# Weight loads moved from the sync queue to the Pool queue, issued as single packets after the first x block lands

A Trainium2 kernel in Tile, reviewed for correctness before it was run.

## The reference

~~~python
import numpy as np
def setup_inputs():
    batch, m, k, n = 16, 512, 1024, 768
    return {
        "x": np.random.randn(batch, m, k).astype(np.float32),
        "weight": np.random.randn(k, n).astype(np.float32),
        "scale": np.float32(0.1),
        "add_value": np.random.randn(batch, m, n).astype(np.float32),
    }
def reference(x: np.ndarray, weight: np.ndarray, scale: float,
              add_value: np.ndarray) -> np.ndarray:
    return (scale * np.matmul(x, weight) + add_value).astype(np.float32)
import numpy as _np_drawn
_drawn = setup_inputs
def setup_inputs():
    _np_drawn.random.seed(67363958)
    return _drawn()
~~~

## The kernel before

This version passed the check below.

~~~python
import dataclasses
from contextlib import ExitStack
import concourse.bass as bass
import concourse.tile as tile
from concourse import mybir
from concourse._compat import with_exitstack
P = 128
G = 8
R = 16
X_SLOTS = 16
A_SLOTS = 32
CUT = 512
MM_BUFS = 4
XT_TILES = 4
VA_BUFS = 2
MOVE = 4
AHEAD = 4
HALF_BLOCK, PAST, SYNC_AT = 64, 4, 4
STREAM = [
    ("w", 0, 4), ("w", 4, 4), ("a", 0, 8),
    ("x", 8, 8), ("a", 8, 8), ("x", 16, 8), ("a", 16, 16), ("x", 24, 8),
    ("x", 32, 8), ("a+", 16, 16), ("o", 0, 8), ("o", 9, 6), ("a", 32, 8), ("x", 40, 8),
    ("a", 40, 8), ("x", 48, 8), ("o", 16, 8), ("o", 24, 8), ("a", 48, 8), ("x", 56, 4),
    ("x", 60, 4), ("a", 56, 8), ("o", 32, 16), ("o", 48, 12),
    ("o", 60, 4),
]
FIRST, ENDING = (0, 8), 48
PAIR, TURN_AT = slice(8, 16, 7), 2
BY_POOL = [(122, 6), (0, 98), (98, 24)]
@with_exitstack
def tile_matmul_scale_add_kernel(
    ctx: ExitStack,
    tc: tile.TileContext,
    x: bass.AP,
    weight: bass.AP,
    scale: float,
    add_value: bass.AP,
    out: bass.AP,
):
    nc = tc.nc
    bf16 = mybir.dt.bfloat16
    fp32 = mybir.dt.float32
    x_f = x.flatten_outer_dims()
    add_f = add_value.flatten_outer_dims()
    out_f = out.flatten_outer_dims()
    M, K = x_f.shape
    _, N = weight.shape
    T = M // P
    KC = K // (2 * P)
    KJ = 2 * KC
    x_v = x_f.rearrange("(g p t) k -> p g t k", p=P, t=R)
    add_v = add_f.rearrange("(g p t) n -> p g t n", p=P, t=R)
    out_v = out_f.rearrange("(g p t) n -> p g t n", p=P, t=R)
    w_v = weight.rearrange("(c p r) n -> p c (r n)", p=P, r=2)
    def rows(view, s, n):
        assert s // R == (s + n - 1) // R
        return view[:, s // R, s % R:s % R + n, :]
    psum = ctx.enter_context(
        tc.tile_pool(name="psum", bufs=1, space=bass.MemoryType.PSUM))
    xs = nc.alloc_sbuf_tensor("xs", [P, X_SLOTS, K], fp32).ap()
    const = ctx.enter_context(tc.tile_pool(name="const", bufs=1))
    ao = const.tile([P, A_SLOTS, N], fp32, name="ao")
    w_bf = const.tile([P, KJ, N], bf16, name="w_bf")
    va = [const.tile([P, MOVE * KC, 4, 64], bf16, name=f"va{i}") for i in range(VA_BUFS)]
    xt = const.tile([P, XT_TILES, KC, P], fp32, name="xt")
    mm = psum.tile([P, MM_BUFS, 1024], fp32, name="mm")
    end_sem = nc.alloc_semaphore("ending")
    w_sem = [tc.alloc_semaphore(f"w{i}") for i in range(2)]
    x_sem = [tc.alloc_semaphore(f"x{i}") for i in range(X_SLOTS // MOVE)]
    a_sem = tc.alloc_semaphore("a")
    o_sem = [tc.alloc_semaphore(f"o{i}") for i in range(2)]
    aside_sem = tc.alloc_semaphore("aside")
    by_act, by_pool, pool_go, turned, casts, done, made = (
        tc.alloc_semaphore(name)
        for name in ("by_act", "by_pool", "pool_go", "turned", "casts", "done", "made"))
    TURNED = MOVE * VA_BUFS
    MADE = TURNED + 2 + MM_BUFS - 2
    W_AT = A_SLOTS - KJ
    def slot(t):
        return t % A_SLOTS
    def store_pair(eng, p, n):
        assert PAIR.stop <= R and PAIR.stop <= A_SLOTS
        eng.dma_start(out_v[p:p + n, 0, PAIR, :], ao[p:p + n, PAIR, :]).then_inc(aside_sem, 16)
    def sync_engine(eng):
        groups, stores, known = 0, [], {}
        def need(sem, value):
            if known.get(sem, 0) < value:
                eng.wait_ge(sem, value)
                known[sem] = value
        for at, (op, s, n) in enumerate(STREAM):
            if at == SYNC_AT:
                eng.addr_align(HALF_BLOCK, offset=PAST, max_nops=0)
            last = s + n - 1
            if op == "w":
                dst = ao[:, W_AT + s:W_AT + s + n, :].rearrange("p (c r) n -> p c (r n)", r=2)
                move, sem = eng.dma_start(dst, w_v[:, s // 2:(s + n) // 2, :]), w_sem[s // 4]
            elif op == "x":
                k = s % X_SLOTS
                if last >= X_SLOTS:
                    moved = 8 * (last + 1 - X_SLOTS) // MOVE
                    need(by_act, moved)
                    need(by_pool, moved)
                move = eng.dma_start(xs[:, k:k + n, :], rows(x_v, s, n))
                sem = x_sem[k // MOVE]
            elif op == "a":
                if groups:
                    need(a_sem, 16 * groups)
                if last == A_SLOTS - 1:
                    need(casts, KJ)
                if s <= PAIR.start + A_SLOTS <= last:
                    need(aside_sem, 16 * len(BY_POOL))
                if s >= A_SLOTS:
                    i = next(j for j, (a, b) in enumerate(stores) if a <= last - 1 - A_SLOTS < a + b)
                    need(o_sem[i % 2], 16 * (i // 2 + 1))
                move = eng.dma_start(ao[:, slot(s):slot(s) + n, :], rows(add_v, s, n))
                sem = a_sem
                groups += 1
            elif op == "a+":
                need(a_sem, 16 * groups)
                eng.sem_inc(a_sem, 16 * (n // G - 1))
                groups += n // G - 1
                continue
            else:
                i = len(stores)
                if i > 1:
                    need(o_sem[i % 2], 16 * (i // 2))
                need(made, MADE + last + 1)
                move = eng.dma_start(rows(out_v, s, n), ao[:, slot(s):slot(s) + n, :])
                sem = o_sem[i % 2] if s < ENDING else end_sem
                stores.append((s, n))
            move.then_inc(sem, 16)
            if op == "x" and n == 2 * MOVE:
                eng.sem_inc(x_sem[k // MOVE + 1], 16)
    def mover(eng, copy, parity, count, go=None, first=0, turns=T // X_SLOTS):
        if go is None:
            eng.preload_act_table(mybir.ActivationFunctionType.Copy)
        with eng.Fori(16 * (first + 1), 16 * (first + turns) + 1, 16) as i:
            for q in range(X_SLOTS // MOVE):
                eng.wait_ge(x_sem[q], i)
                eng.wait_ge(turned, i + (4 * q - 12) if q < 3 else i)
                if go is not None:
                    eng.sem_inc(go, 1)
                k = MOVE * q
                src = xs[:, k:k + MOVE, :].rearrange("p i (c b k) -> p (i c) b k", b=4, k=64)
                for a in (parity, parity + 2):
                    for b in range(4):
                        copy(va[q % VA_BUFS][32 * b:32 * b + 32, :, a, :],
                             src[32 * a:32 * a + 32, :, b, :]).then_inc(count, 1)
    def vector_engine(eng):
        ao_g = ao.rearrange("p (g t) n -> p g t n", t=G)
        def cast_w(s, n):
            eng.wait_ge(w_sem[s // 4], 16)
            eng.tensor_copy(w_bf[:, s:s + n, :], ao[:, W_AT + s:W_AT + s + n, :]).then_inc(casts, n)
        def turn(move, half, moves=None):
            if half == 0:
                eng.wait_ge(by_act, moves)
                eng.wait_ge(by_pool, moves)
            q = 2 * half * KC
            eng.transpose(
                xt[:, 2 * half:2 * half + 2, :, :].rearrange("p i c m -> p (i c m)"),
                va[move % VA_BUFS][:, q:q + 2 * KC, :, :].bitcast(fp32).rearrange("p c a k -> p (c a k)"),
            ).then_inc(turned, 2)
        def finish(pair, at, products):
            eng.wait_ge(done, products)
            a = ao_g[:, at, 2 * pair:2 * pair + 2, :]
            q = 2 * (pair % 2)
            eng.scalar_tensor_tensor(
                a, mm[:, q:q + 2, 0:N], float(scale), a,
                op0=mybir.AluOpType.mult, op1=mybir.AluOpType.add).then_inc(made, 2)
        def group(i, at, last):
            eng.wait_ge(a_sem, i)
            for p in range(4):
                finish(p, at, i + (4 * p - 12) if p < 3 else i)
                if p < 2 or not last:
                    turn(1 if p < 2 else 0, p % 2, i + 8 if p == 2 else i)
        cast_w(0, 4)
        cast_w(4, 4)
        turn(0, 0, 8)
        turn(0, 1)
        with eng.Fori(16, 2 * T, 16) as i:
            group(i, bass.ds((i // 16 + A_SLOTS // G - 1) % (A_SLOTS // G), 1), False)
        s = slot(T - G) // G
        group(2 * T, slice(s, s + 1), True)
    def product(eng, acc, x_j, w_j, j):
        eng.ldweights(x_j, tile_position=(0, 0))
        for n0, n1 in ((0, CUT), (CUT, N)):
            m = eng.add_instruction(mybir.InstMatmult(
                start_tensor_calc=(j == 0), stop_tensor_calc=(j == KJ - 1),
                tile_size=(P, P), tile_position=(0, 0), ldweights=False,
                name=nc.get_next_instruction_name(), engine=eng.engine,
                ins=[eng.lower_ap(w_j[:, n0:n1]), eng.lower_ap(x_j, for_matmul_weights=True)],
                outs=[eng.lower_ap(acc[:, n0:n1])]))
        return m
    def tensor_engine(eng):
        eng.sem_inc(x_sem[1], 16)
        eng.sem_inc(turned, TURNED)
        eng.sem_inc(made, MADE)
        eng.wait_ge(casts, KJ)
        with eng.Fori(TURNED + 2, TURNED + 2 + T, XT_TILES) as i:
            for q in range(XT_TILES):
                if q % 2 == 0:
                    eng.wait_ge(turned, i + q if q else i)
                    eng.wait_ge(made, i + q if q else i)
                for j in range(KJ):
                    x2 = xt[:, q, j // 2, :].bitcast(bf16).rearrange("p (m r) -> p r m", r=2)
                    m = product(eng, mm[:, q, :], x2[:, j % 2, :], w_bf[:, j, :], j)
                if q % 2:
                    m.then_inc(done, 4)
    for eng in (nc.scalar, nc.vector):
        eng.addr_align(HALF_BLOCK, offset=PAST, max_nops=0)
    s, n = FIRST
    place = dataclasses.replace(xs[:, s:s + n, :], dep_tracking_offset=P * X_SLOTS * K)
    first = nc.sync.dma_start(place, rows(x_v, s, n))
    first.then_inc(x_sem[0], 16)
    tc.no_tile_sem_insts.add(first.ins.name)
    with tc.tile_critical(no_gpsimd_drain=True):
        sync_engine(nc.sync)
        mover(nc.scalar, nc.scalar.copy, 0, by_act)
        mover(nc.gpsimd, nc.gpsimd.tensor_copy, 1, by_pool, pool_go, 0, TURN_AT)
        nc.gpsimd.wait_ge(made, MADE + PAIR.stop)
        for p, n in BY_POOL:
            store_pair(nc.gpsimd, p, n)
        nc.gpsimd.addr_align(HALF_BLOCK, offset=PAST, max_nops=0)
        mover(nc.gpsimd, nc.gpsimd.tensor_copy, 1, by_pool, pool_go, TURN_AT, T // X_SLOTS - TURN_AT)
        vector_engine(nc.vector)
        tensor_engine(nc.tensor)
    ctx.close()
    tc.close()
    tc.compile()
    ending = 16 * sum(op == "o" and s >= ENDING for op, s, n in STREAM)
    nc.sync.wait_ge(end_sem, ending).then_inc(end_sem, -ending)
_INS = ['x', 'weight', 'scale', 'add_value']
_OUTS = [((16, 512, 768), 'float32')]
_NUMBERS = {'scale': 0.10000000149011612}
def kernel(**inputs):
    import numpy as _np
    import concourse.bacc as _bacc
    import concourse.tile as _tile
    from concourse import mybir as _mybir
    from concourse.bass_utils import run_bass_kernel_spmd as _run
    nc = _bacc.Bacc("TRN2", target_bir_lowering=False, num_devices=1)
    arrays, args = {}, []
    for name in _INS:
        if name in _NUMBERS:
            args.append(_NUMBERS[name])
            continue
        a = _np.ascontiguousarray(inputs[name])
        if a.dtype.kind in "iu":
            a = a.astype(_np.int64)
        arrays[f"in_{name}_dram"] = a
        args.append(nc.dram_tensor(f"in_{name}_dram", a.shape, _mybir.dt.from_np(a.dtype), kind="ExternalInput").ap())
    for i, (shape, dtype) in enumerate(_OUTS):
        dt = _mybir.dt.from_np(_np.dtype(dtype))
        args.append(nc.dram_tensor(f"out_{i}_dram", shape, dt, kind="ExternalOutput").ap())
    with _tile.TileContext(nc) as tc:
        tile_matmul_scale_add_kernel(tc, *args)
    r = _run(nc, [arrays], core_ids=[0])
    got = tuple(r.results[0][f"out_{i}_dram"] for i in range(len(_OUTS)))
    return got[0]
~~~

## The change

The two weight loads leave the sync engine's stream and are issued by GpSimd through a new `load_weight` helper with `single_packet=True`. GpSimd first waits for the first x block, so the weight traffic does not compete with the load that the movers need first. The sync queue can then start at once on `add_value` and the second x block. `SYNC_AT` drops from 4 to 2 so that the address alignment stays in front of the same stream entry.

~~~diff
--- before.py
+++ after.py
@@ -14,11 +14,11 @@
 XT_TILES = 4
 VA_BUFS = 2
 MOVE = 4
 AHEAD = 4
-HALF_BLOCK, PAST, SYNC_AT = 64, 4, 4
+HALF_BLOCK, PAST, SYNC_AT = 64, 4, 2
 STREAM = [
-    ("w", 0, 4), ("w", 4, 4), ("a", 0, 8),
+    ("a", 0, 8),
     ("x", 8, 8), ("a", 8, 8), ("x", 16, 8), ("a", 16, 16), ("x", 24, 8),
     ("x", 32, 8), ("a+", 16, 16), ("o", 0, 8), ("o", 9, 6), ("a", 32, 8), ("x", 40, 8),
     ("a", 40, 8), ("x", 48, 8), ("o", 16, 8), ("o", 24, 8), ("a", 48, 8), ("x", 56, 4),
     ("x", 60, 4), ("a", 56, 8), ("o", 32, 16), ("o", 48, 12),
@@ -80,8 +80,12 @@
         return t % A_SLOTS
     def store_pair(eng, p, n):
         assert PAIR.stop <= R and PAIR.stop <= A_SLOTS
         eng.dma_start(out_v[p:p + n, 0, PAIR, :], ao[p:p + n, PAIR, :]).then_inc(aside_sem, 16)
+    def load_weight(eng):
+        for s in (0, 4):
+            dst = ao[:, W_AT + s:W_AT + s + 4, :].rearrange("p (c r) n -> p c (r n)", r=2)
+            eng.dma_start(dst, w_v[:, s // 2:s // 2 + 2, :], single_packet=True).then_inc(w_sem[s // 4], 16)
     def sync_engine(eng):
         groups, stores, known = 0, [], {}
         def need(sem, value):
             if known.get(sem, 0) < value:
@@ -90,12 +94,9 @@
         for at, (op, s, n) in enumerate(STREAM):
             if at == SYNC_AT:
                 eng.addr_align(HALF_BLOCK, offset=PAST, max_nops=0)
             last = s + n - 1
-            if op == "w":
-                dst = ao[:, W_AT + s:W_AT + s + n, :].rearrange("p (c r) n -> p c (r n)", r=2)
-                move, sem = eng.dma_start(dst, w_v[:, s // 2:(s + n) // 2, :]), w_sem[s // 4]
-            elif op == "x":
+            if op == "x":
                 k = s % X_SLOTS
                 if last >= X_SLOTS:
                     moved = 8 * (last + 1 - X_SLOTS) // MOVE
                     need(by_act, moved)
@@ -215,8 +216,10 @@
     tc.no_tile_sem_insts.add(first.ins.name)
     with tc.tile_critical(no_gpsimd_drain=True):
         sync_engine(nc.sync)
         mover(nc.scalar, nc.scalar.copy, 0, by_act)
+        nc.gpsimd.wait_ge(x_sem[0], 16)
+        load_weight(nc.gpsimd)
         mover(nc.gpsimd, nc.gpsimd.tensor_copy, 1, by_pool, pool_go, 0, TURN_AT)
         nc.gpsimd.wait_ge(made, MADE + PAIR.stop)
         for p, n in BY_POOL:
             store_pair(nc.gpsimd, p, n)
~~~

## The check

The check is the build for the chip, then a run in the instruction-level simulator with its race detector on. The run must end, and the outputs must be finite and agree with the reference within bounds. The ways it can end:

A. it passes
B. a data race: two accesses to the same memory (SBUF, PSUM or DRAM) that nothing orders
C. a semaphore race: a wait that different increments can meet, or an increment or clear that is not ordered with a wait and can change what the wait sees
D. deadlock or hang: instructions wait on each other for ever, whether the build finds the cycle, the simulator stops, or the run times out
E. NaN or inf turns up in an output or on the way
F. wrong values: finite, but they differ from the reference by more than the check allows
G. a read of memory that was never written or still holds another tile's data, or an access out of bounds
H. the build refuses the kernel: no space, an operand or instruction that the hardware rules do not allow, or a check of the builder such as low-precision accumulation
I. the chip stops the program with an error

## The review, before the run

**Weight staging in `ao` slots 24..31 (`W_AT = 32 - 8`).** The new writer is GpSimd's two DMAs. The reader is `cast_w`, which waits `w_sem[s // 4]` for 16. Each `w_sem` receives exactly one DMA increment of 16, so no wait can be met by half of each load. The next writer of these slots is `("a", 16, 16)` on sync. Its `last` is 31, so `if last == A_SLOTS - 1: need(casts, KJ)` still holds it until both casts are done (4 + 4 = 8). The chain DMA, `w_sem`, Vector, `casts`, sync does not depend on which queue issued the weights. `("a", 0, 8)` and `("a", 8, 8)` touch slots 0..15 only.

**Order lost on the sync queue.** The removed `"w"` branch called no `need()` and did not change `groups`, `stores` or `known`. Every later wait value on sync is therefore the same. Removing two entries shifts indices by two, and `SYNC_AT = 2` still names `("a", 8, 8)`.

**The new wait `nc.gpsimd.wait_ge(x_sem[0], 16)`.** The first increment of `x_sem[0]` is the `first` DMA, +16. The next comes from `("x", 16, 8)`, which needs `by_act` and `by_pool` at 8·(24−16)/4 = 16. `by_pool` grows only in the mover, behind this wait, so only `first` can satisfy it. The mover's own first wait uses the same semaphore and value. The early `sem_inc(x_sem[1], 16)` on TensorE is unchanged and still covered by waiting on `x_sem[0]` first.

**Deadlock.** GpSimd waits on a DMA that sync issues before the critical section, with no condition. It issues the weights and then enters the mover. Moves 0 and 1 need `turned` at 4 and 8, which TensorE's initial `TURNED = 8` meets. Both movers therefore reach 16 without Vector, and sync passes `("x", 16, 8)`. Move 2 needs `turned` at 12, which needs `turn(0, 0, 8)` and `turn(0, 1)`, which follow the casts, which need only the weights. Sync's `casts` wait has the same source. No cycle closes. The later part of the stream waits for the same values as before.

**Indices and layout.** For s = 0 and 4, `w_v[:, s // 2:s // 2 + 2, :]` is c = 0..1 and 2..3. The destination is the same rearranged `[128, 2, 1536]` view as before, and W row `c*256 + 2p + r` still matches the transposed x. Dtypes are fp32 on both sides, so no cast is involved.

**Software descriptor path.** The kernel already issues `store_pair` from GpSimd inside the same critical section, so the queue and `no_gpsimd_drain=True` are proven. Each weight DMA is 128 × 2 runs of 6144 bytes over 16 engines: 16 data descriptors per engine plus a completion. The Trainium skill's page "DMA: Bandwidth & Descriptors" gives a packet ceiling of 64 descriptors and calls 4096 bytes only preferable. One packet here is about 96 KiB, which is long but under the descriptor ceiling. That ring use is also small.

**Uninitialised reads and numerics.** TensorE waits `casts` at 8 before its first product, and the casts wait for the loads, so no unwritten weight is read. Arithmetic and accumulation order are unchanged.

**Space.** No allocation changes: 64 + 96 + 12 + 16 + 8 = 196 KiB per partition, as before.

**Least trusted place.** `single_packet=True` on a plain `dma_start` from GpSimd is used nowhere else in the kernel. If the builder rejects that keyword, or its packet size, the failure would be a build refusal. The counts above give no reason for one. A second, smaller doubt is the shifted instruction addresses in front of `addr_align(..., max_nops=0)`, which affect placement and no data.

Chances: A 0.87, B 0.02, C 0.02, D 0.03, E 0.005, F 0.01, G 0.01, H 0.03, I 0.005.

Forecast: A.

## The result

The version passed the check. It also gave the right result on a Trainium2 chip.

## An earlier try

An earlier version of this change failed with a semaphore race:

~~~text
SemaphoreRace: Pool (I-192) waits for semaphore $103 x0 >= 1, which can be met part-way through SP (I-69) (incremented it to 16): on hardware the wait may pass before all of it has landed.
~~~

From that version to this one:

~~~diff
--- before.py
+++ after.py
@@ -217,7 +217,7 @@
     with tc.tile_critical(no_gpsimd_drain=True):
         sync_engine(nc.sync)
         mover(nc.scalar, nc.scalar.copy, 0, by_act)
-        nc.gpsimd.wait_ge(x_sem[0], 1)
+        nc.gpsimd.wait_ge(x_sem[0], 16)
         load_weight(nc.gpsimd)
         mover(nc.gpsimd, nc.gpsimd.tensor_copy, 1, by_pool, pool_go, 0, TURN_AT)
         nc.gpsimd.wait_ge(made, MADE + PAIR.stop)
~~~

## Which parts matter

Each of these was run through the same check:

- the change without its part at lines 94 to 97 (from `if op == "w":`) of the kernel before: passed the check
- the change without its part at lines 219 to 219 (from `mover(nc.gpsimd, nc.gpsimd.tensor_copy, 1, by_pool, pool_go, 0, TURN_A`) of the kernel before: deadlocked ("DeadlockException: Deadlock detected! / simulate(): machine quiescent with 13 timeline(s) still parked — deadlock: /   core 0 I-171: parked on SemWait { wait: SyncWait { sync_type: semaphore, id: 114, ant_name: Some("turned"), wait_mode: sem_ge_reg, wait_value: None, wait_reg: Some("Activation_tmp_168") }, receive_overhead_ns: 8 }")

## Why

**Pacing wait on Pool.** `nc.gpsimd.wait_ge(x_sem[0], 16)` demands the whole increment of `first`. Only `first` can bring that semaphore from 0 to 16. The next increment comes from `("x", 16, 8)`, which needs `by_pool` at 8·(24−16)/4 = 16, that is two Pool moves of eight copies. Those copies come after this wait in Pool's program order.

The small slip here is the earlier try, `wait_ge(x_sem[0], 1)`. The detector refused it: "can be met part-way through SP (I-69) (incremented it to 16)". The diff between the two tries is that one number, so the threshold decided the outcome. The wait does not protect the weight transfer's own bytes: `load_weight` writes `ao` slots 24 to 31, while `first` writes `xs`. The ambiguous count was rejected all the same. The Trainium skill's page "DMA: Bandwidth & Descriptors" says that only the full 16 means all data has landed.

**Weight data to the casts.** Each load carries its own semaphore, `.then_inc(w_sem[s // 4], 16)`, and `cast_w` waits for 16 on the same one. The two loads may finish in either order without filling each other's count. One shared semaphore with waits at 16 and 32 would have let a mix of both loads meet the first wait; that variant was not run.

**Reuse of the staging slots.** The next writer of slots 24 to 31 is `("a", 16, 16)` on sync. It is held by `if last == A_SLOTS - 1: need(casts, KJ)`, with `KJ` = 8 met only after both casts add 4. This wait names the reader's completion, not the loader's queue, so it survives the move from sync to Pool.

**Place in Pool's program.** The loads precede the first `mover`. Moves 0 and 1 need `turned` at 4 and 8, met by TensorE's `sem_inc(turned, TURNED)` with 8. Move 2 needs 12, which takes two `turn` calls, and Vector reaches them only after both `cast_w` calls.

The run without the part at line 219 has neither the wait nor the loads, and it deadlocked. The printed timeline is parked on `turned`, in a wait using `Activation_tmp_168`. By the counts, ScalarE passes moves 0 and 1 and first lacks `turned` at move 2, since `("x", 8, 8)` gives it `x_sem[2]` without any condition. Placing `load_weight` after that mover should close the same loop, because Pool would itself wait for 12 before issuing the weights; that was not run.

**Sync stream.** The `"w"` branch had no `need()` and did not touch `groups` or `stores`, so the remaining wait values are unchanged. The run without the part at lines 94 to 97 passed. With no `"w"` entry in `STREAM`, the retained branch is never taken, so deleting it is cleanup. `SYNC_AT = 2` still selects `("a", 8, 8)`.

**Not settled.** No run separates the pacing wait from the loads, drops `single_packet=True`, or leaves `SYNC_AT` at 4. Whether any of these is needed for a right result is not shown. No timing is shown either.

## On a chip

A simulator pass leaves open whether the weight transfers, about 96 KiB in one packet per engine, behave the same on the real DMA rings; the run on a Trainium2 chip gave the right result, which answers it for the runs made but not for every timing. The size comes from the shapes in the code, taking an even split over 16 engines and one packet per load on each, and the page "DMA: Bandwidth & Descriptors" gives 64 descriptors as a packet's ceiling and 4096 bytes only as the preferred size.

## The review in hindsight

The forecast was right. Two steps decided it. The first was "only `first` can satisfy it", reached by counting `by_pool` to 16 behind the new wait. The second was the chain "which follow the casts, which need only the weights", which shows why the loads must be issued before Pool's wait at move 2. The deadlock in the run without that part fits this chain.

The review checked which increment meets the new wait but did not say why the value has to be the full 16. The earlier try, which waited for 1, failed on exactly that point.

One claim is a little too strong: "the queue and `no_gpsimd_drain=True` are proven" rests on `store_pair`, which issues without `single_packet=True`. The review made up for this by naming that argument as the least trusted place and leaving a small chance for a build refusal.

## What to carry to other kernels

When a DMA moves to another engine's queue, list each wait on its data and on its buffer's reuse, and check that those waits name semaphores rather than rely on the old queue's order. Then find the first wait in the new engine's program that depends on that DMA, and place the issue ahead of it. A wait on a DMA's semaphore should ask for that DMA's full increment, here 16 from a count of 0, even when it serves only to pace other work: a threshold of 1 was refused here as a semaphore race.
